# A change to a kernel

A Trainium2 kernel in Tile. Each change is traced through the code before it is run; then its result is given, and at the end why.

## The inputs

From the reference program:

~~~python
D_MODEL = 1024
BATCH = 1
SEQ = 1024
DEPTH = 1
EPS = 1e-6
Q_BLOCK = 128
H_A = 8
QK_NOPE = 128
QK_ROPE = 64
V_DIM = 128
Q_LORA = 256
KV_LORA = 128
ROPE_THETA = 10000.0
H_B = 16
KV_B = 4
GROUP = H_B // KV_B
HD_B = 64
WINDOW = 128
NUM_BUCKETS = 32
MAX_DISTANCE = 128
D_FF = 2816
CONV_W = 3
W_IN_SIZES = (Q_LORA, KV_LORA + QK_ROPE, H_B * HD_B, KV_B * HD_B, KV_B * HD_B, D_MODEL, D_MODEL)
W_IN_COLS = sum(W_IN_SIZES)
W_IN_SPLITS = tuple(int(s) for s in np.cumsum(W_IN_SIZES)[:-1])
kernel_name = "hybrid_mla_swa_gated_convffn_encoder"
_drawn_inputs = setup_inputs
def setup_inputs(seed: int = 0) -> dict:
    key = jax.random.key(seed)
    ks = jax.random.split(key, 20)
    f32 = jnp.float32
    L = DEPTH
    def nrm(k, shape, scale):
        return jax.random.normal(k, shape, f32) * scale
    def gain(k, shape):
        return 1.0 + 0.05 * jax.random.normal(k, shape, f32)
    return {
        "x": jax.random.normal(ks[0], (BATCH, SEQ, D_MODEL), f32),
        "positions": jnp.arange(SEQ, dtype=jnp.int32),
        "norm1_g": gain(ks[1], (L, D_MODEL)),
        "w_in": nrm(ks[2], (L, D_MODEL, W_IN_COLS), D_MODEL ** -0.5),
        "q_a_norm_g": gain(ks[3], (L, Q_LORA)),
        "w_q_b": nrm(ks[4], (L, Q_LORA, H_A * (QK_NOPE + QK_ROPE)), Q_LORA ** -0.5),
        "kv_a_norm_g": gain(ks[5], (L, KV_LORA)),
        "w_kv_b": nrm(ks[6], (L, KV_LORA, H_A * (QK_NOPE + V_DIM)), KV_LORA ** -0.5),
        "rel_bias": nrm(ks[7], (NUM_BUCKETS, H_B), 0.5),
        "sinks": nrm(ks[8], (L, H_B), 0.5),
        "w_out": nrm(ks[9], (L, D_MODEL, D_MODEL), D_MODEL ** -0.5),
        "norm2_g": gain(ks[10], (L, D_MODEL)),
        "w_up": nrm(ks[11], (L, D_MODEL, 2 * D_FF), D_MODEL ** -0.5),
        "conv_w": nrm(ks[12], (L, CONV_W, 2 * D_FF), CONV_W ** -0.5),
        "conv_b": nrm(ks[13], (L, 2 * D_FF), 0.02),
        "w_down": nrm(ks[14], (L, D_FF, D_MODEL), D_FF ** -0.5),
        "final_norm_g": gain(ks[15], (D_MODEL,)),
    }
def setup_inputs(seed=0):
    import zlib
    import numpy as np
    out = dict(_drawn_inputs(seed))
    spreads = {}
    factors = {'norm1_g': 6.766,
     'q_a_norm_g': 8.0,
     'kv_a_norm_g': 8.0,
     'sinks': 8.0,
     'conv_b': 22.712,
     'norm2_g': 8.0}
    for name, (base, spread) in spreads.items():
        noise = np.random.default_rng([zlib.crc32(name.encode()), seed]).standard_normal(out[name].shape)
        drawn = base * np.exp(spread * noise) if base else spread * noise
        out[name] = __import__('jax').numpy.asarray(drawn.astype(out[name].dtype))
    for name, factor in factors.items():
        out[name] = (out[name] * factor).astype(out[name].dtype)
    return out
~~~

## The kernel

This version passes the check below. Parts that the changes do not touch are left out, as marked.

~~~python
import math
from contextlib import ExitStack
import numpy as np
import concourse.bass as bass
import concourse.tile as tile
from concourse import mybir
from concourse._compat import with_exitstack
from concourse.masks import make_identity
F32 = mybir.dt.float32
BF16 = mybir.dt.bfloat16
F32R = mybir.dt.float32r
I32 = mybir.dt.int32
# ... lines 13 to 16 left out
P = 128
S = 1024
D = 1024
NT = S // P
KD = D // P
# ... lines 22 to 29 left out
KV_B = 4
HD_B = 64
# ... lines 32 to 35 left out
HQ = P // 2
BAND = HQ + 2 * WINDOW
LAT = Q_LORA + KV_LORA + ROPE
C_Q = LAT
C_K = C_Q + H_B * HD_B
C_V = C_K + KV_B * HD_B
C_GA = C_V + KV_B * HD_B
# ... lines 43 to 54 left out
SECOND = 'PE'.split()
FIRST = "PE Activation".split()
ORDER = 'b0 a0 d0 b1 a1 d1'.split()
# ... lines 58 to 64 left out
def f32(ap):
    return ap.bitcast(F32)
@with_exitstack
def encoder_layer(ctx, tc, x, positions, norm1_g, w_in, q_a_norm_g, w_q_b, kv_a_norm_g, w_kv_b,
# ... lines 69 to 74 left out
    wp = ctx.enter_context(tc.tile_pool(name="wp", bufs=1))
# ... lines 76 to 88 left out
    def weights(src, a, b, pool=None):
        raw = wp.tile([P, a, b], F32, tag="raw", bufs=2, name="raw")
        nc.sync.dma_start(raw, src)
        n = 4 if pool is None else 1
        hi = (pool or wp).tile([P, a, b], F32R, tag="whi", bufs=n, name="whi")
        lo = (pool or wp).tile([P, a, b], F32R, tag="wlo", bufs=n, name="wlo")
        nc.scalar.copy(hi, raw)
        for i in range(0, a, a // 2):
            q = slice(i, i + a // 2)
            nc.gpsimd.tensor_tensor(lo[:, q], raw[:, q], f32(hi[:, q]), op=ALU.subtract)
        return hi, lo
    def weights4(src, a, b, c):
        raw = wp.tile([P, a, b, c], F32, tag="raw", bufs=2, name="raw")
        for i in range(a):
            nc.sync.dma_start(raw[:, i], src[:, i])
        hi = wp.tile([P, a, b, c], F32R, tag="whi", bufs=4, name="whi")
        lo = wp.tile([P, a, b, c], F32R, tag="wlo", bufs=4, name="wlo")
        nc.scalar.copy(hi, raw)
        for i in range(a):
            nc.gpsimd.tensor_tensor(lo[:, i], raw[:, i], f32(hi[:, i]), op=ALU.subtract)
        return hi, lo
# ... lines 110 to 112 left out
    def split(hi, lo, src):
        nc.scalar.copy(hi, src)
        nc.vector.tensor_tensor(lo, src, f32(hi), op=ALU.subtract)
    def three(ps, terms):
        n = len(terms)
        for i, (a, b) in enumerate(terms):
            nc.tensor.matmul(ps, a, b, start=(i == 0), stop=(i == n - 1))
# ... lines 120 to 155 left out
    for j in range(2):
        ht_h.append(big([P, KD, 512], f"ht_h{j}"))
        ht_l.append(big([P, KD, 512], f"ht_l{j}"))
    with ExitStack() as p0:
        rp = p0.enter_context(tc.tile_pool(name="rp", bufs=1))
        ps = p0.enter_context(tc.tile_pool(name="ps0", bufs=1, space=PSUM))
# ... lines 162 to 164 left out
        def load_x(i):
            xts.append(rp.tile([P, D], F32, tag="xt", bufs=4, name="xt"))
            nc.sync.dma_start(xts[i], x[i * P:(i + 1) * P, :])
        def load_wl(j):
            raw = rp.tile([P, 2, LAT], F32, tag="wraw", bufs=4, padded_shape=[P, 2, 512], name="wlraw")
            nc.sync.dma_start(raw, w_in[2 * P * j:2 * P * (j + 1), :LAT].rearrange("(k p) c -> p k c", p=P))
            hi = rp.tile([P, 2, LAT], F32R, name=f"wlhi{j}")
            lo = rp.tile([P, 2, LAT], F32R, name=f"wllo{j}")
            wl.append((hi, lo, raw))
        def wl_hi(j, eng):
            hi, _, raw = wl[j]
            if eng is nc.scalar:
                eng.copy(hi, raw)
            else:
                eng.tensor_copy(hi, raw)
        def wl_lo(j, eng):
            hi, lo, raw = wl[j]
            eng.tensor_tensor(lo, raw, f32(hi), op=ALU.subtract)
        warm = ps.tile([P, 512], F32, tag="pj", bufs=4, name="warm")
        for _ in range(WARM):
# ... lines 185 to 204 left out
        def normed(i):
            xt = xts[i]
            for c in range(2 if i == 0 else 1):
                c = slice(c * 512, (c + 1) * 512) if i == 0 else slice(0, D)
                nc.vector.scalar_tensor_tensor(xt[:, c], xt[:, c], rs[i], n1row[:, c], op0=ALU.mult, op1=ALU.mult)
            pt = pts[i] = ps.tile([P, KD, P], F32, tag="pt", bufs=2, name="pt")
            for k in range(KD):
                nc.tensor.transpose(pt[:, k, :], xt[:, k * P:(k + 1) * P], ident)
        def parted(i):
            hf, tok = i // 4, slice(i % 4 * P, (i % 4 + 1) * P)
            split(ht_h[hf][:, :, tok], ht_l[hf][:, :, tok], pts.pop(i))
        pjs = {}
        def latents(i, ks=range(KD)):
            if i not in pjs:
                pjs[i] = ps.tile([P, 512], F32, tag="pj", bufs=4, name="pj")
            tok = slice(i % 4 * P, (i % 4 + 1) * P)
            for k in ks:
                wh, wlo = wl[k // 2][0][:, k % 2, :], wl[k // 2][1][:, k % 2, :]
                th, tl = ht_h[i // 4][:, k, tok], ht_l[i // 4][:, k, tok]
                for j, (a, b) in enumerate(((th, wh), (th, wlo), (tl, wh))):
# ... lines 225 to 252 left out
        for t in range(KD):
            if t < KD:
                tb_d[t] = dp.tile([2, HQ, TW], F32, name=f"tb_d{t}")
                nc.sync.dma_start(tb_d[t], tc_d[2 * t:2 * t + 2, None, :].broadcast_to([2, HQ, TW]))
        srow = row(rp, sinks, H_B, "srow")
        for j in range(2):
            rows = slice(j * HQ, (j + 1) * HQ)
# ... lines 260 to 266 left out
        def absorb_load():
            for src in (wq_v[:, 0, :, :NOPE], wq_v[:, 1, :, :NOPE], kv_w[:, :, :NOPE]):
                raw = rp.tile([P, H_A, NOPE], F32, tag="wraw", bufs=4, name="wqn")
                nc.sync.dma_start(raw, src)
                wqn.append(raw)
        def absorb_turn(h):
# ... lines 273 to 276 left out
            nc.scalar.copy(wt, pw[:, :3])
        def absorb(h):
            wt = wts.pop(h)
# ... lines 280 to 285 left out
        def rope_tables():
            pos_i = rp.tile([P, NT], I32, tag="wt", bufs=2, padded_shape=[P, 3 * P], name="pos_i")
# ... lines 288 to 298 left out
            nc.vector.tensor_scalar(kk, kk, MAGIC, None, op0=ALU.subtract)
            kh_ = rp.tile(shape, F32, name="kh_")
            nc.vector.tensor_scalar(kh_, kk, 1.0 / 4096.0, MAGIC, op0=ALU.mult, op1=ALU.add)
            nc.vector.tensor_scalar(kh_, kh_, MAGIC, 4096.0, op0=ALU.subtract, op1=ALU.mult)
            nc.vector.tensor_tensor(kk, kk, kh_, op=ALU.subtract)
# ... lines 304 to 311 left out
        def tile_step(i):
# ... lines 313 to 329 left out
            pj = pjs.pop(i)
# ... lines 331 to 342 left out
            if i >= NT - 2:
                j = slice(0, 4) if i == NT - 2 else slice(4, NT)
                kt1, kt2 = [rp.tile([P, 4, ROPE], F32, tag="jq", bufs=2, name="kt") for _ in range(2)]
# ... lines 346 to 365 left out
    def absorb_into(u, pair, pj):
        qs[u] = pair
        h, hf = u % H_A, u // H_A
        tok = slice(hf * 512, (hf + 1) * 512)
        terms = []
        for k in range(2):
            wh, wlo = [w[:, k, h % 4] for w in wqk[u // 4]]
            terms += [(wh, lt["h"][:, k, tok]), (wh, lt["l"][:, k, tok]), (wlo, lt["h"][:, k, tok])]
        three(pj, terms)
        split(pair[0], pair[1], pj)
    with ExitStack() as pa:
        ap_ = pa.enter_context(tc.tile_pool(name="ap_", bufs=1, reuse_waits="tile"))
        ps = pa.enter_context(tc.tile_pool(name="psA", bufs=1, space=PSUM, reuse_waits="tile"))
        def project(w, hf, post):
            hi, lo = w()
            pj = ps.tile([P, 512], F32, tag="pj", bufs=3, name="pj")
            tok = slice(hf * 512, (hf + 1) * 512)
            for k in range(KD):
                for j, (a, b) in enumerate(((hi, ht_h[hf]), (hi, ht_l[hf]), (lo, ht_h[hf]))):
# ... lines 385 to 389 left out
        def once(c0):
            got = []
            def w():
                if not got:
                    got.append(columns(w_in, c0, P))
# ... lines 395 to 397 left out
        def keys(g):
            w = once(C_K + g * HD_B)
            def post(pj, tok):
                if tok.start == 0:
                    for gg in (g, g + 1):
                        kws[gg] = [ap_.tile([P, S], F32R, tag="kw", bufs=4, name="kw") for _ in range(2)]
                for j in range(2):
                    kh, kl = kws[g + j]
                    a = slice(j * HD_B, (j + 1) * HD_B)
                    b = slice((1 - j) * HD_B, (2 - j) * HD_B)
                    nc.scalar.copy(kh[a, tok], pj[a, :])
                    nc.scalar.copy(kh[b, tok], pj[a, :])
                    nc.vector.tensor_tensor(kl[a, tok], pj[a, :], f32(kh[a, tok]), op=ALU.subtract)
                    nc.vector.tensor_tensor(kl[b, tok], pj[a, :], f32(kh[a, tok]), op=ALU.subtract)
            return [project(w, hf, post) for hf in range(2)]
        qss = {}
        def queries(t):
            w = once(C_Q + t * P)
            def post(pj, tok):
                hf = tok.start // 512
                qss[t, hf] = ap_.tile([P, 512 // HQ, 2, HQ], F32R, tag="qs", bufs=4, name="qs")
                for j in range(2):
                    q_ = qss[t, hf][:, :, j]
                    a = slice(j * HD_B, (j + 1) * HD_B)
                    b = slice((1 - j) * HD_B, (2 - j) * HD_B)
                    src = pj[a, :].rearrange("p (m c) -> p m c", c=HQ)
                    nc.scalar.mul(q_[a], src, HD_B ** -0.5)
                    nc.vector.scalar_tensor_tensor(q_[b], src, HD_B ** -0.5, f32(q_[a]),
                                                   op0=ALU.mult, op1=ALU.subtract)
            return [project(w, hf, post) for hf in range(2)]
        gts = {}
        def gates(t, name, c0):
            w = once(c0 + t * P)
            def post(pj, tok):
                hf = tok.start // 512
                g_ = ap_.tile([P, 512], F32, tag="g", bufs=6, name="g")
                gts[t, name, hf] = g_
                nc.vector.tensor_copy(g_, pj)
                if (name, hf) == ("a", 1):
                    for nm_, h_ in (("b", 0), ("b", 1), ("a", 0), ("a", 1)):
                        nc.scalar.activation(gts[t, nm_, h_], gts[t, nm_, h_], AF.Sigmoid)
                    for h_ in range(2):
                        nc.sync.dma_start(ga_d[t][:, h_ * 512:(h_ + 1) * 512], gts.pop((t, "a", h_)))
            return [project(w, hf, post) for hf in range(2)]
        ltiles = []
        def load_lt(n):
            while len(ltiles) < min(n, NT):
                lt_ = ap_.tile([P, c_kr], F32, tag="ob", bufs=3, padded_shape=[P, 512], name="ltile")
                nc.sync.dma_start(lt_, lat_d[len(ltiles)])
                ltiles.append(lt_)
        load_lt(1)
        vw = ap_.tile([P, NT, KV_B, 2 * HD_B], F32R, name="vw")
        def values():
            wv = [columns(w_in[4 * P * j:4 * P * (j + 1)], C_V, KV_B * HD_B) for j in range(2)]
            for i in range(NT):
                tok = slice(i % 4 * P, (i % 4 + 1) * P)
                pj = ps.tile([P, 512], F32, tag="pj", bufs=3, name="pv")
                pv = pj[:, :KV_B * HD_B]
                terms = []
                for k in range(KD):
                    wh, wlo = wv[k // 4][0][:, k % 4, :], wv[k // 4][1][:, k % 4, :]
                    th, tl = ht_h[i // 4][:, k, tok], ht_l[i // 4][:, k, tok]
                    terms += [(th, wh), (th, wlo), (tl, wh)]
                three(pv, terms)
                split(vw[:, i, :, :HD_B], vw[:, i, :, HD_B:], pv.rearrange("p (g d) -> p g d", d=HD_B))
                yield
        def rotated():
            wr = weights4(wq_v[:, :, :, NOPE:], 2, H_A, ROPE)
            def turn(*srcs):
                pt = ps.tile([P, 512], F32, tag="sc", bufs=2, name="ptq")
                for c, src in enumerate(srcs):
                    nc.tensor.transpose(pt[:, c * P:(c + 1) * P], src, ident)
                return pt.rearrange("p (c t) -> p c t", t=P)
            def turned_q(i, t1):
                pf = turn(*[t1[:, 2 * c:2 * c + 2] for c in range(4)])
                qt_ = ap_.tile([P, H_A, P], F32R, tag="qs", bufs=4, name="qt_")
                for j in range(2):
                    a = slice(j * ROPE, (j + 1) * ROPE)
                    b = slice((1 - j) * ROPE, (2 - j) * ROPE)
                    nc.scalar.copy(qt_[a, j::2], pf[a])
                    nc.vector.tensor_tensor(qt_[b, j::2], pf[a], f32(qt_[a, j::2]), op=ALU.subtract)
                nc.sync.dma_start(qr_d[i // 4][:, :, i % 4 * P:(i % 4 + 1) * P], f32(qt_))
            last = None
            parts = {}
            krr = ap_.tile([P, NT, 2, ROPE], F32, tag="qs", bufs=4, name="krr")
            for j in range(0, NT, 4):
                j = slice(j, j + 4)
                nc.gpsimd.tensor_copy(krr[:, j], kr[:, j, None, :].broadcast_to([P, 4, 2, ROPE]))
            def prep(i):
# ... lines 487 to 494 stand in the diff
                parts[i] = lh, ll
            prep(0)
            for i in range(NT):
                yield
                lh, ll = parts.pop(i)
                pj = ps.tile([P, 512], F32, tag="pj", bufs=3, name="pjr")
                pr = pj.rearrange("p (h c) -> p h c", c=ROPE)
                terms = []
                for k in range(2):
                    terms += [(lh[:, k], wr[0][:, k]), (lh[:, k], wr[1][:, k]), (ll[:, k], wr[0][:, k])]
                three(pr, terms)
                if i + 1 < NT:
                    prep(i + 1)
                if last is not None:
                    turned_q(i - 1, last)
                sh = [P, H_A, ROPE]
                t1 = ap_.tile(sh, F32, tag="g", bufs=6, name="t1")
                t2 = ap_.tile(sh, F32, tag="g", bufs=6, name="t2")
                hsh = [P, H_A, hr]
                rope(t1, pr, cosv[:, i, None, :].broadcast_to(hsh), sinv[:, i, None, :].broadcast_to(hsh), t1, t2)
                last = t1
            yield
            turned_q(NT - 1, last)
            yield
        def dense_start(j):
            if j == 1:
                for j in range(2):
                    lt[j] = big([P, H_A, 512], f"qr{j}")
                    for c in range(0, H_A, 2):
                        nc.sync.dma_start(f32(lt[j][:, c:c + 2]), qr_d[j][:, c:c + 2])
                return
            for nm_, d_ in (("h", lt_d[0]), ("l", lt_d[1])):
                lt[nm_] = big([P, 4, S], "lt_" + nm_)
                for c in range(4):
                    nc.sync.dma_start(f32(lt[nm_][:, c]), d_[:, c])
            return
            yield
        def absorb_early(u):
            raw = wp.tile([P, 2, 512], F32R, tag="raw", bufs=2, name="qearly")
            absorb_into(u, [raw[:, j] for j in range(2)], ps.tile([P, 512], F32, tag="pj", bufs=3, name="pje"))
            return
            yield
# ... lines 537 to 543 stand in the diff
                bt = bts[t] = ap_.tile([P, BAND], F32, tag="bt", bufs=2, name="bt")
                for j in range(2):
                    nc.sync.dma_start(bt[j * HQ:(j + 1) * HQ],
                                      bass.AP(tb_d[t].tensor, tb_d[t].offset + j * HQ * TW + P - 1,
                                              [[TW - 1, HQ], [1, BAND]]))
            bt = bts[t]
            flat = sts[t, n] = ap_.tile([P, 2 * BAND + 2], F32, tag="st", bufs=3, name="st")
            nm = cp.tile([P, 2], F32, tag="nm", bufs=4, name="nm")
            sm = cp.tile([P, 2], F32, tag="sm", bufs=4, name="sm")
            spans = []
            for e in range(2):
                q0 = (2 * n + e) * HQ
                k0, k1 = max(q0 - WINDOW, 0), min(q0 + HQ + WINDOW, S)
                a = 1 + e * BAND + k0 - q0 + WINDOW
                spans.append((k0, k1, a, a + k1 - k0, k0 - q0 + WINDOW))
            if n == 0:
                nc.gpsimd.memset(flat[:, 1 + BAND:1 + BAND + HQ], 0.0)
            if n == NT - 1:
                nc.gpsimd.memset(flat[:, 1 + BAND - HQ:1 + BAND], 0.0)
            ends = [spans[0][2] - 1, spans[1][3]]
            nc.gpsimd.tensor_copy(flat[:, ends[0]:ends[1] + 1:ends[1] - ends[0]],
                                  nsink[:, t:t + 1].broadcast_to([P, 2]))
            for e in range(2):
                k0, k1, a, b, c0 = spans[e]
                m = 2 * n + e
                sc = ps.tile([P, 512], F32, tag="sc", bufs=2, name="sc")
                q_ = qss[t, m // 8][:, m % 8].rearrange("p j q -> p (j q)")
                three(sc[:, :k1 - k0], [(q_, kws[g][0][:, k0:k1]), (q_, kws[g][1][:, k0:k1])])
                nc.vector.tensor_tensor_reduce(
                    out=flat[:, a:b], in0=sc[:, :k1 - k0], in1=bt[:, c0:c0 + k1 - k0], scale=-1.0,
                    scalar=nsink[:, t:t + 1], op0=ALU.add, op1=ALU.min, accum_out=nm[:, e:e + 1])
                ex = flat[:, a - 1:b] if e == 0 else flat[:, a:b + 1]
                nc.scalar.activation(ex, ex, AF.Exp, bias=nm[:, e:e + 1], scale=-1.0, accum_out=sm[:, e:e + 1])
            ri = cp.tile([P, 2], F32, tag="ri", bufs=4, name="ri")
            nc.vector.reciprocal(ri, sm)
            if 0 < n < NT - 1:
                pn = flat[:, 1:1 + 2 * BAND].rearrange("p (e c) -> p e c", e=2)
                nc.gpsimd.tensor_tensor(pn, pn, ri[:, :, None].broadcast_to([P, 2, BAND]), op=ALU.mult)
            else:
                for e in range(2):
# ... lines 584 to 595 stand in the diff
            lo, hi = int(n == 0), 4 - int(n == NT - 1)
# ... lines 597 to 614 stand in the diff
                obs[t, hf] = ap_.tile([P, 512], F32, tag="ob", bufs=3, name="ob")
# ... lines 616 to 631 stand in the diff
            for j in range(2):
                nc.vector.tensor_tensor(ob[j * HD_B:(j + 1) * HD_B, q0].rearrange("p (e q) -> p e q", q=HQ),
                                        pov[:HD_B, :, j], t2[:, :, j], op=ALU.add)
            if n == NT - 1:
                for hf in range(2):
                    ob = obs.pop((t, hf))
                    nc.vector.tensor_tensor(ob, ob, gts.pop((t, "b", hf)), op=ALU.mult)
                    nc.sync.dma_start(mb_d[t][:, hf * 512:(hf + 1) * 512], ob)
        def drain(gen):
            for _ in gen:
                pass
        rot = rotated()
        next(rot)
# ... lines 645 to 650 stand in the diff
        drain(q0_[0])
        s1(0, 0)
        drain(q0_[1])
        def steps():
            for t in range(KD):
                gb, ga = gates(t, "b", C_GB), gates(t, "a", C_GA)
                if t < KD - 1:
                    q_ = queries(t + 1)
                    gens = [gb[0], gb[1], ga[0], q_[0], ga[1], q_[1]]
                    total = 24
                    if t % 4 == 3:
                        gens += keys((t + 1) // 2)
                        total = 32
                else:
                    gens = [dict(b=gb, a=ga, d=[dense_start(0), dense_start(1)])[c][int(i)] for c, i in ORDER] + [absorb_early(u) for u in range(PRE)]
                    total = END
                chain_ = (None for gen in gens for _ in gen)
                done, pos = 0, 0
                for n in range(NT):
                    for stage in range(3):
                        if stage == 0:
                            if n + 1 < NT:
                                s1(t, n + 1)
                            elif t + 1 < KD:
                                s1(t + 1, 0)
                        elif stage == 1:
                            s2(t, n)
                        elif n > 0:
                            s3(t, n - 1)
# ... lines 680 to 689 stand in the diff
                    if n == NT - 1:
                        drain(chain_)
# ... lines 692 to 699 stand in the diff
                pass
        drain(todo)
        s3(KD - 1, NT - 1)
    ck.close()
    c1 = ExitStack()
    cc1 = c1.enter_context(tc.tile_pool(name="cc1", bufs=1, reuse_waits="tile"))
    def sub(eng, dst, a, b):
        eng.tensor_tensor(dst, a, b, op=ALU.subtract)
    def add(eng, dst, a, b):
        eng.tensor_tensor(dst, a, b, op=ALU.add)
    x2_d = [[dp.tile([P, 512], F32, name=f"x2_d{i}_{cf}") for cf in range(2)] for i in range(NT)]
    tiles = [(0, i) for i in range(NT)] + [(1, i) for i in (6, 7, 2, 3, 0, 4, 1, 5)]
    wos = {0: [], 1: []}
    mparts = {}
    def load_mixed(n):
        cf, i = tiles[n]
        if cf == 1 and n < NT + 2:
            return
        t = [cc1.tile([P, KD, P], F32R, tag="mh", bufs=5, name="mh") for _ in range(2)]
        mparts[i] = [[t[j][:, k] for k in range(KD)] for j in range(2)]
        for j in range(2):
            if i < 4:
                nc.sync.dma_start(f32(t[j]), mx_d[0][:, i, j])
                continue
            nc.sync.dma_start(f32(t[j][:, :KD - 1]), mx_d[1][:, i - 4, j, :KD - 1])
            if cf == 0:
                mparts[i][j][KD - 1] = late_mixed[j][:, (i - 4) * P:(i - 3) * P]
            else:
                nc.sync.dma_start(f32(t[j][:, KD - 1]), mx_l[:, i - 4, j])
    wo_raw = []
    late_mixed = []
    def out_product(n, py, xt):
        cf, i = tiles[n]
        cols = slice(cf * 512, (cf + 1) * 512)
        m = mparts[i]
        terms = []
        for j, (wh, wlo) in wos[cf]:
            for k in range(2):
                mh, ml = m[0][2 * j + k], m[1][2 * j + k]
                terms += [(mh, wh[:, k]), (mh, wlo[:, k]), (ml, wh[:, k])]
        three(py, terms)
        add(nc.vector, xt, py, xt)
        nc.sync.dma_start(x2_d[i][cf], xt)
    with ExitStack() as pb:
        bp = pb.enter_context(tc.tile_pool(name="bp", bufs=1, reuse_waits="tile"))
        ps = pb.enter_context(tc.tile_pool(name="psB", bufs=1, space=PSUM, reuse_waits="tile"))
        lt_h, lt_l = lt["h"], lt["l"]
        scale = 1.0 / math.sqrt(NOPE + ROPE)
        def absorbed(u):
            pair = [bp.tile([P, 512], F32R, tag="q", bufs=4, name="q") for _ in range(2)]
            absorb_into(u, pair, ps.tile([P, 512], F32, tag="pj", bufs=1, name="pjq"))
        pes = {}
        def scores(i):
            u, qt = i // 4, i % 4
            h, qr = u % H_A, lt[u // H_A]
            qh, ql = qs[u]
            q0 = slice(qt * P, (qt + 1) * P)
            sc = ps.tile([P, S], F32, tag="sc", bufs=2, name="sc")
            for kf in range(2):
                kc = slice(kf * 512, (kf + 1) * 512)
                three(sc[:, kc], [(qh[:, q0], lt_h[:, 2, kc]), (qh[:, q0], lt_l[:, 2, kc]), (ql[:, q0], lt_h[:, 2, kc]),
                                  (qr[:, h, q0], lt_h[:, 3, kc]), (qr[:, h, q0], lt_l[:, 3, kc])])
            nm = cp.tile([P, 1], F32, tag="nmb", bufs=4, name="nmb")
            nc.vector.tensor_reduce(nm, sc, axis=AX.X, op=ALU.max, negate=True)
            nms = cp.tile([P, 1], F32, tag="nms", bufs=4, name="nms")
            nc.vector.tensor_scalar(nms, nm, scale, None, op0=ALU.mult)
            sm = cp.tile([P, 1], F32, tag="smb", bufs=4, name="smb")
            pe = pes[i] = bp.tile([P, S], F32, tag="p", bufs=3, name="p")
            nc.scalar.activation(pe, sc, AF.Exp, bias=nms, scale=scale, accum_out=sm)
            ri = cp.tile([P, 1], F32, tag="rib", bufs=4, name="rib")
            nc.vector.reciprocal(ri, sm)
            nc.gpsimd.tensor_tensor(pe, pe, ri.broadcast_to([P, S]), op=ALU.mult)
        pT = {}
        def turned(i):
            u, qt = i // 4, i % 4
            pe = pes.pop(i)
            if qt == 0:
                pT[u] = [[bp.tile([P, 4, 512], F32R, tag="pT", bufs=4, name="pT") for _ in range(2)] for _ in range(2)]
            qq = slice(qt * P, (qt + 1) * P)
            for gk in range(2):
                pt = ps.tile([P, 4, P], F32, tag="pt", bufs=2, name="pt")
                for c in range(4):
                    kcol = (gk * 4 + c) * P
                    nc.tensor.transpose(pt[:, c, :], pe[:, kcol:kcol + P], ident)
                split(pT[u][0][gk][:, :, qq], pT[u][1][gk][:, :, qq], pt)
        ocs = {}
        def weighted(u):
            th, tl = pT.pop(u)
            po = ps.tile([P, 512], F32, tag="po", bufs=1, name="po")
            terms = []
            for gk in range(2):
                for c in range(4):
                    vh, vl = ct[0][:, gk * 4 + c, :], ct[1][:, gk * 4 + c, :]
                    terms += [(vh, th[gk][:, c, :]), (vh, tl[gk][:, c, :]), (vl, th[gk][:, c, :])]
            three(po, terms)
            oh_, ol_ = [bp.tile([P, 512], F32R, tag="oc", bufs=2, name="oc") for _ in range(2)]
            split(oh_, ol_, po)
            ocs[u] = oh_, ol_
        def mixed(u):
            h, hf = u % H_A, u // H_A
            tok = slice(hf * 512, (hf + 1) * 512)
            oh_, ol_ = ocs.pop(u)
            pj = ps.tile([P, 512], F32, tag="pj", bufs=1, name="pjo")
            wh, wlo = wv[0][:, h, :], wv[1][:, h, :]
            three(pj, [(wh, oh_), (wh, ol_), (wlo, oh_)])
# ... lines 805 to 809 left out
            if u == ni // 4 - 1:
                late_mixed.extend([cc1.tile([P, 512], F32R, tag="tt", bufs=2, name="late") for _ in range(2)])
                add(nc.vector, mbt, mbt, gat)
                nc.scalar.copy(late_mixed[0], mbt)
# ... lines 814 to 818 left out
            nc.scalar.copy(gat.bitcast(F32R), mbt)
            sub(nc.gpsimd, mbt.bitcast(F32R), mbt, gat)
            for j, src in enumerate((gat, mbt)):
# ... lines 822 to 829 left out
        split(ct[0], ct[1], cv)
        wvr = wp.tile([P, H_A, VD], F32, tag="raw", bufs=2, name="wvr")
        nc.sync.dma_start(wvr, kv_w[:, :, NOPE:])
        wv = [bp.tile([P, H_A, VD], F32R, name=f"wv{j}") for j in range(2)]
        nc.scalar.copy(wv[0], wvr)
        nc.gpsimd.tensor_tensor(wv[1], wvr, f32(wv[0]), op=ALU.subtract)
# ... lines 836 to 840 left out
            out_product(n, ps.tile([P, S], F32, tag="sc", bufs=2, name="pyb")[:, :512], xt)
            load_mixed(n + 2)
        for i in range(ni):
# ... lines 844 to 855 left out
            if i in (ni - 16, ni - 14, ni - 12, ni - 7):
                j = len(wos[0])
                wos[0].append((j, columns(w_out[2 * P * j:2 * P * (j + 1)], 0, 512)))
# ... lines 859 to 861 left out
            if i == ni - 1:
                for j in range(2):
                    wo_raw.append(wp.tile([P, 2, 512], F32, tag="raw", bufs=2, name="wo_raw"))
# ... lines 865 to 877 left out
    def operand(shape, src, eng):
        pair = ring[0] % 2
        ring[0] += 1
        t = wp.tile([P, 2] + shape, F32R, tag=("whi", "wlo")[pair], bufs=4, name="op")
        nc.scalar.copy(t[:, 0], src)
# ... lines 883 to 893 left out
                a = wp.tile([P, S], F32, tag="raw", bufs=2, name="ra")
                w = wp.tile([P, D], F32, tag="raw", bufs=2, name="rw")
            elif f == 1:
                a = wp.tile([P, S], F32, tag="whi", bufs=4, name="ra")
                w = wp.tile([P, D], F32, tag="wlo", bufs=4, name="rw")
            else:
                a = dpool["raw"].tile([P, S], F32, tag="ra", bufs=6, name="ra")
                w = dpool["raw"].tile([P, D], F32, tag="rw", bufs=6, name="rw")
# ... lines 902 to 906 left out
    def operand2(src, eng):
# ... lines 908 to 913 left out
        nc.scalar.copy(t[:, 0], src)
# ... lines 915 to 964 left out
    def preps(f):
# ... lines 966 to 973 left out
        if f == 0:
            wv_, sp_ = [dpool["xp"].tile([P, KD, P], F32, tag="xt", bufs=3, name="wu") for _ in range(2)]
# ... lines 976 to 1001 left out
    first = [0, 0, 1] + [0] * 5 + [1] * 6
    todo = (p for g in [(next(gens[f]) for f in first)] + gens[2:] for p in g)
    todo2 = (p for group in groups for p in preps2(group))
    ready = []
    def operand_next():
        p = next(todo, None)
        if p is not None:
            ready.append(p)
# ... lines 1010 to 1014 left out
        return ready.pop(0)
    bxs, byz = {}, {}
    c3 = ExitStack()
    ps = c3.enter_context(tc.tile_pool(name="psC", bufs=1, space=PSUM, reuse_waits="tile"))
    with ExitStack() as pc:
# ... lines 1020 to 1024 left out
        def second(i, xt, end=False):
# ... lines 1026 to 1030 left out
            pt = ps.tile([P, KD, P], F32, tag="pt", bufs=3, name="pt")
            for k in range(KD):
                nc.tensor.transpose(pt[:, k], hn[:, k * P:(k + 1) * P], ident)
            turns[i] = pt
            q = slice(i % 4 * P, (i % 4 + 1) * P)
            def put(c, src, eng):
                hi, lo = hs[c][:, 0, :, q], hs[c][:, 1, :, q]
                nc.scalar.copy(hi, src)
                sub(eng, lo, src, f32(hi))
# ... lines 1040 to 1042 left out
            if i < 4:
                put(B11, pt[:, :4], nc.vector)
                put(B21, pt[:, 4:], nc.vector)
            elif not end:
                put(B22, pt[:, 4:], nc.vector)
            if (i + 4) % NT not in turns:
                return
            p0, p1 = turns.pop(i % 4), turns.pop(i % 4 + 4)
            b11, b21, b12, b22 = p0[:, :4], p0[:, 4:], p1[:, :4], p1[:, 4:]
            c12 = part()
            nc.scalar.copy(c12, b12)
# ... lines 1054 to 1067 left out
        waiting = []
        xts = {}
        def load_x(n):
# ... lines 1071 to 1074 left out
            cols = slice(cf * 512, (cf + 1) * 512)
            nc.sync.dma_start(xt[:, cols], x[i * P:(i + 1) * P, cols])
        def late_weights():
            wo_late = hq.tile([P, 4, 2, 512], F32, tag="hs", bufs=3, name="wo_late")
            for j in (2, 3):
                wo_raw.append(wo_late[:, j])
                nc.sync.dma_start(wo_raw[j], w_out[2 * P * j:2 * P * (j + 1), 512:].rearrange("(k p) c -> p k c", p=P))
        def rest(n):
# ... lines 1083 to 1089 left out
            if n == NT - 1:
                n2row.append(row(cc, norm2_g, D, "n2row"))
            if n == NT:
                for j in range(4):
                    hi = wp.tile([P, 2, 512], F32R, tag="whi", bufs=4, name="whi")
                    lo = wp.tile([P, 2, 512], F32R, tag="wlo", bufs=4, name="wlo")
                    nc.scalar.copy(hi, wo_raw[j])
                    sub(nc.vector, lo, wo_raw[j], f32(hi))
                    wos[1].append((j, (hi, lo)))
                hs.extend([hq.tile([P, 2, 4, 512], F32R, tag="hs", bufs=3, name=f"hs{j}") for j in range(4, 7)])
            xt = xts.pop(n)
            out_product(n, ps.tile([P, 512], F32, tag="py", bufs=2, name="py"), xt[:, cf * 512:(cf + 1) * 512])
            if cf == 1:
                if waiting:
                    second(*waiting.pop())
                waiting.append((i, xt))
# ... lines 1106 to 1112 left out
        ready += [next(todo) for _ in range(3)]
        second(*waiting.pop(), True)
        for f in (0, 1):
            bxs[f] = ps.tile([P, 512], F32, tag="py", bufs=2, name="bx")
        byz[0] = ps.tile([P, 2, 512], F32, tag="pt", bufs=3, name="byz")
        for bank, j, c in ((bxs[0], 0, B11), (bxs[1], 1, B11), (byz[0][:, 0], 0, B21)):
            product(bank, ready.pop(j), c, True)
        ready += [next(todo) for _ in range(5)]
    c1.close()
    with ExitStack() as pd:
        dd = pd.enter_context(tc.tile_pool(name="dd", bufs=1, reuse_waits="tile"))
        dpool["dd"] = dd
        ready += [next(todo) for _ in range(LEAD - len(ready))]
        def conv(c, f):
            if f == NF - 1:
                t = wp.tile([P, S], F32, tag="whi", bufs=4, name="t")
# ... lines 1129 to 1136 left out
        def kept(bank):
            t = dd.tile([P, 512], F32, tag="k", bufs=4, name="k")
            nc.scalar.copy(t, bank)
            return t
        T0h, T1h = slice(0, 512), slice(512, S)
        def unit(f):
            if f not in bxs:
                bxs[f] = ps.tile([P, 512], F32, tag="py", bufs=2, name="bx")
                product(bxs[f], operand_next(), B11, True)
            if f not in byz:
                byz[f] = ps.tile([P, 2, 512], F32, tag="pt", bufs=3, name="byz")
                product(byz[f][:, 0], operand_next(), B21, True)
            bx, by, bz = bxs.pop(f), byz[f][:, 0], byz.pop(f)[:, 1]
# ... lines 1150 to 1164 left out
            nc.scalar.copy(cv[:, T0h], bx)
# ... lines 1166 to 1169 left out
            else:
                last_act.append(tg)
# ... lines 1172 to 1176 left out
    with ExitStack() as pe_:
        for name in ("op", "x2", "part", "raw"):
            dpool[name] = pe_.enter_context(tc.tile_pool(name="d_" + name, bufs=1, reuse_waits="tile"))
        ps = pe_.enter_context(tc.tile_pool(name="psE", bufs=1, space=PSUM, reuse_waits="tile"))
        next(todo2)
        x2 = [dpool["x2"].tile([P, D], F32, name=f"x2_{i}") for i in range(NT)]
        for _ in range(2):
# ... lines 1184 to 1189 left out
        late = {}
        halves = (slice(0, 512), slice(512, D))
        def finish_first(i, c):
            y = dpool["raw"].tile([P, D], F32, tag="ra", bufs=6, name="y")
            part, b = [cp.tile([P, 1], F32, tag=t_, bufs=4, name=t_) for t_ in ("ssr", "ssb")]
            nc.scalar.activation(y[:, halves[c]], x2[i][:, halves[c]], AF.Square, accum_out=part)
            nc.vector.tensor_scalar(b, part, 1.0 / D, EPS, op0=ALU.mult, op1=ALU.add)
            nc.gpsimd.tensor_tensor(x2[i][:, halves[c]], x2[i][:, halves[c]], fgrow[:, halves[c]], op=ALU.mult)
            late[i] = y, b
        def finish(i, c):
            y, b = late.pop(i)
            part = cp.tile([P, 1], F32, tag="ss", bufs=4, name="ss5")
            nc.scalar.activation(y[:, halves[c]], x2[i][:, halves[c]], AF.Square, accum_out=part)
# ... lines 1203 to 1206 left out
            nc.vector.scalar_tensor_tensor(y[:, halves[c]], x2[i][:, halves[c]], r2, fgrow[:, halves[c]],
                                           op0=ALU.mult, op1=ALU.mult)
            nc.scalar.mul(y[:, halves[1 - c]], x2[i][:, halves[1 - c]], r2)
# ... lines 1210 to 1212 left out
        for gi, group in enumerate(groups):
# ... lines 1214 to 1216 left out
            for bank, phase, outs in phases:
                up_ = phase in (0, 1, 3)
                opers = []
                for pair in group:
                    next(todo2, None)
                    opers.append(ready2.pop((phase, pair)))
# ... lines 1223 to 1225 left out
                for j, tp in turns_:
# ... lines 1227 to 1229 left out
                    tok = slice(tp * P, (tp + 1) * P)
                    for n, (l_, r_) in enumerate(((a[:, 0, tok], w[:, 0]), (a[:, 0, tok], w[:, 1]),
# ... lines 1232 to 1234 left out
                for tp in range(4):
                    b_ = banks[bank, tp]
                    i = outs[0] * 4 + tp
                    cols = slice(outs[1] * 512, (outs[1] + 1) * 512)
# ... lines 1239 to 1259 left out
def kernel(**inputs):
# ... lines 1261 to 1267 left out
    for name, a in given.items():
        arrays[f"in_{name}_dram"] = a
        args.append(nc.dram_tensor(f"in_{name}_dram", a.shape, mybir.dt.from_np(a.dtype), kind="ExternalInput").ap())
    for i, (shape, dtype) in enumerate(_OUTS):
        dt = mybir.dt.from_np(np.dtype(dtype))
        args.append(nc.dram_tensor(f"out_{i}_dram", shape, dt, kind="ExternalOutput").ap())
# ... lines 1274 to 1278 left out
~~~

## The check

Each version is built for the chip and then run in the instruction-level simulator with its race detector on. The run must end, and the outputs must be finite and agree with the reference within bounds. A version can fail by a data race, a semaphore race, a deadlock, NaN or inf, wrong values, a read of memory that it has not written, or a refusal by the build. The simulator fills memory that was never written with NaN and refuses most reads of bytes that still belong to an earlier tile. Tile gives a tile its slot at its first write; tiles of one tag take their slots in the order in which the code first writes them, while other ready work may be reordered; a deadlock over slots is found when the kernel is built. The race detector takes semaphore waits and drains, with what follows from them, as order. Queue order serves between TensorE's matmuls and transposes, except in the row-tile case below; on another engine it does not order a compute instruction's write after an earlier compute instruction's read, whatever the distance. It also counts as data races, when nothing orders them, two engines on one PSUM bank and 32-partition quadrant, reads included; two matmuls from different row tiles of one tiling mode into one bank and quadrant; and two Pool instructions in which different Q7 cores both read or both write the same 16 partitions, the cores being counted from each operand's start partition. A wait on an engine's compute instruction covers its earlier compute instructions. Most reads of SBUF or PSUM bytes last written under another tensor's name are refused, padding included.

## Change 1, to the kernel above

~~~diff
--- before.py
+++ after.py
@@ -487,8 +487,8 @@
                 tok = slice(i * P, (i + 1) * P)
                 load_lt(i + 3)
                 pq = turn(*[ltiles[i][:, c * P:(c + 1) * P] for c in range(3)], krr[:, i])
-                lh = ap_.tile([P, 4, P], F32R, tag="pth", bufs=2, name="lth")
-                ll = ap_.tile([P, 4, P], F32R, tag="ptl", bufs=2, name="ltl")
+                lh = ap_.tile([P, 4, P], F32R, tag="pth", bufs=2, padded_shape=[P, 6, P], name="lth")
+                ll = ap_.tile([P, 4, P], F32R, tag="ptl", bufs=2, padded_shape=[P, 6, P], name="ltl")
                 split(lh, ll, pq)
                 nc.sync.dma_start(lt_d[0][:, :, tok], f32(lh))
                 nc.sync.dma_start(lt_d[1][:, :, tok], f32(ll))
@@ -537,7 +537,6 @@
         bts = {}
         obs = {}
         sts = {}
-        pts_ = {}
         def s1(t, n):
             g = t // 2
             if n == 0:
@@ -584,12 +583,6 @@
                     _, _, a, b, _ = spans[e]
                     nc.gpsimd.tensor_tensor(flat[:, a:b], flat[:, a:b], ri[:, e:e + 1].broadcast_to([P, b - a]),
                                             op=ALU.mult)
-        vds = {}
-        def halves(g, u):
-            vd = vds[g, u] = ap_.tile([P, 2, 2, 2 * HD_B], F32R, tag="vd", bufs=4, name="vd")
-            for h in range(2):
-                for r in range(2):
-                    nc.gpsimd.tensor_copy(vd[r * HQ:(r + 1) * HQ, :, h], vw[h * HQ:(h + 1) * HQ, 2 * u:2 * u + 2, g])
         def s2(t, n):
             st = sts.pop((t, n))
             pt = ps.tile([P, 8, P], F32, tag="pt", bufs=1, name="ptw")
@@ -597,18 +590,13 @@
             for i, c in enumerate((0, 1, 3, 4, 2)):
                 if lo <= i < hi or i == 4:
                     nc.tensor.transpose(pt[:, i], st[:, 1 + c * P:1 + (c + 1) * P], ident)
-            pth = ap_.tile([P, 4, P], F32R, tag="pth", bufs=2, name="pth")
-            ptl = ap_.tile([P, 4, P], F32R, tag="ptl", bufs=2, name="ptl")
-            ptx = ap_.tile([P, 2, P], F32R, tag="ptx", bufs=2, name="ptx")
-            split(pth[:, lo:hi], ptl[:, lo:hi], pt[:, lo:hi])
-            for e in range(2):
-                if (e, n) not in ((0, NT - 1), (1, 0)):
-                    a, b = slice(e * HQ, (e + 1) * HQ), slice((1 - e) * HQ, (2 - e) * HQ)
-                    nc.scalar.copy(ptx[a, e], pt[a, 4])
-                    nc.vector.tensor_tensor(ptx[b, e], pt[a, 4], f32(ptx[a, e]), op=ALU.subtract)
-            pts_[t, n] = pth, ptl, ptx
+            pth, ptl = pths[n % 2]
+            split(pth[:, 1 + lo:1 + hi], ptl[:, 1 + lo:1 + hi], pt[:, lo:hi])
+            if n < NT - 1:
+                split(pth[:HQ, 0], ptl[:HQ, 0], pt[:HQ, 4])
+            if n > 0:
+                split(pth[HQ:, 5], ptl[HQ:, 5], pt[HQ:, 4])
         def s3(t, n):
-            pth, ptl, ptx = pts_.pop((t, n))
             g = t // 2
             hf, nn = n // 4, n % 4
             if nn == 0:
@@ -616,16 +604,11 @@
             ob = obs[t, hf]
             q0 = slice(nn * P, (nn + 1) * P)
             po = ps.tile([P, 512], F32, tag="po", bufs=1, name="po")
-            both, first, second = slice(0, 2 * P), slice(0, P), slice(P, 2 * P)
-            terms = [(both, vw[:, n, g, :], w[:, 1:3]) for w in (pth, ptl)]
-            if n > 0:
-                terms += [(first, vw[:, n - 1, g, :], w[:, 0]) for w in (pth, ptl)]
-                terms.append((second, vds[g, (n - 1) // 2][:, (n - 1) % 2, 1], ptx[:, 1]))
-            if n < NT - 1:
-                terms += [(second, vw[:, n + 1, g, :], w[:, 3]) for w in (pth, ptl)]
-                terms.append((first, vds[g, (n + 1) // 2][:, (n + 1) % 2, 0], ptx[:, 0]))
-            for i, (to, v, w) in enumerate(terms):
-                nc.tensor.matmul(po[:, to], v, w, start=i == 0, stop=i == len(terms) - 1)
+            terms = []
+            for c in range(max(n - 1, 0), min(n + 2, NT)):
+                blocks = [slice(1, 6, 4), slice(2, 4), slice(0, 5, 4)][c - n + 1]
+                terms += [(vw[:, c, g, :], w[:, blocks]) for w in pths[n % 2]]
+            three(po[:, :2 * P], terms)
             pov = po[:, :2 * P].rearrange("p (e j q) -> p e j q", j=2, q=HQ)
             t2 = ap_.tile([HD_B, 2, 2, HQ], F32, tag="t2", bufs=2, name="t2")
             nc.scalar.copy(t2, pov[HD_B:])
@@ -645,6 +628,10 @@
         for _ in values():
             next(rot, None)
         drain(rot)
+        pths = [[ap_.tile([P, 6, P], F32R, tag=t, bufs=2, name=t) for t in ("pth", "ptl")] for _ in range(2)]
+        for w in pths[0] + pths[1]:
+            nc.gpsimd.memset(f32(w[HQ:, 0]), 0.0)
+            nc.gpsimd.memset(f32(w[:HQ, 5]), 0.0)
         for gen in keys(0):
             drain(gen)
         q0_ = queries(0)
@@ -680,10 +667,6 @@
                         elif t > 0:
                             s3(t - 1, NT - 1)
                         pos += 1
-                        if stage == 2:
-                            late = t * NT + n - NT - 4
-                            if late >= 0 and late % 2 == 0 and late % (2 * NT) < NT and late // (2 * NT) < KV_B - 1:
-                                halves(late // (2 * NT) + 1, late % (2 * NT) // 2)
                         while done < math.ceil(total * pos / 24):
                             next(chain_, None)
                             done += 1
@@ -692,8 +675,6 @@
                     if (t, n) == (KD - 1, ABS):
                         wqk[0] = absorbing(0)
                     yield t, n
-        for u in range(NT // 2):
-            halves(0, u)
         todo = steps()
         with tc.manual_schedule(engines={mybir.EngineType.PE}):
             while next(todo) != (KD - 1, MANUAL):
~~~

### Trace

1. The diff by hunk.
 - `prep`: `lth`/`ltl` (tags `pth`, `ptl`, bufs 2) get `padded_shape=[P, 6, P]`.
 - `pts_` is dropped.
 - `halves` and `vds` (tag `vd`) are dropped; these were Pool copies of `vw`.
 - `s2`: three fresh tiles become `pths[n % 2]`, written in blocks 0 to 5; tag `ptx` goes.
 - `s3`: the matmuls become up to six, each over `po[:, :2 * P]`, with block slices.
 - After `drain(rot)`: four persistent `[P, 6, P]` tiles, with eight Pool memsets.
 - In `steps`: the late `halves` calls and the opening four go.

2. What do the blocks hold? BAND = 64 + 256 = 320, so `flat` carries 640 columns, or five chunks of 128. For tile n, span e=0 starts at key 128n-128. Chunk 0 is key tile n-1, chunk 1 is tile n, and the first 64 columns of chunk 2 are the first half of tile n+1. Span e=1 starts at key 128n-64, so the last 64 columns of chunk 2 are the second half of tile n-1. Chunk 3 is tile n and chunk 4 is tile n+1. The order `(0, 1, 3, 4, 2)` puts these in `pt[:, 0..4]`, the mixed chunk at index 4.

3. Does the write in `s2` match the read in `s3`? `pth[:, 1 + lo:1 + hi]` gives block 1 = (e0, n-1), 2 = (e0, n), 3 = (e1, n), 4 = (e1, n+1). `pth[:HQ, 0]` is e0 of the first half of tile n+1, and `pth[HQ:, 5]` is e1 of the second half of tile n-1; both keep their partitions. In `s3`, c = n-1 takes `slice(1, 6, 4)`, blocks 1 and 5, which is e0 and e1. c = n takes blocks 2 and 3. c = n+1 takes `slice(0, 5, 4)`, blocks 0 and 4. Each pair lands as e0 then e1 in the 256 columns of `po`, matching `pov`'s `(e j q)`. The mapping is right, and the missing halves are zeros.

4. Are the ends safe?
 - n=0: lo=1 and hi=4, so blocks 2 to 4 and block 0's low half are written. The range of c is 0 to 1, reading 2, 3 and 0, 4. Blocks 1 and 5 are not read.
 - n=3: all six blocks are written and read.
 - n=7: hi=3, so blocks 1 to 3 and block 5's high half are written; c is 6 and 7, reading 1, 5, 2, 3. Blocks 0 and 4 are not read.
 No stale value from n-2 enters.

5. Are the unwritten halves ever NaN? `memset(f32(w[HQ:, 0]), 0.0)` and `memset(f32(w[:HQ, 5]), 0.0)` run over all four tiles. Later writes touch only `[:HQ, 0]` and `[HQ:, 5]`, so the zeros persist over all t. Every byte read has a writer under the same tile, and `vw` is filled by `values()` first. This closes.

6. Could `s2` overwrite what an `s3` still needs? The stage order is `s1(n+1)`, `s2(n)`, `s3(n-1)`. `s2(t, 2)` writes `pths[0]`, last read by `s3(t, 0)`, issued at n=1 stage 2. Across t: `s2(t+1, 0)` writes `pths[0]` after `s3(t, 6)`; `s3(t, 7)` reads `pths[1]` at n=0 stage 2, before `s2(t+1, 1)`. The final `s3(KD - 1, NT - 1)` reads `pths[1]` after all writes. The code order is correct, and Tile tracks the write-after-read on one tile, so a wait from PE to ScalarE and VectorE exists.

7. Slots: can the persistent tiles deadlock? Tag `pth` has two slots, used by eight `lth` tiles whose users are all issued by `drain(rot)`. Then two `pth` tiles take the slots in memset order and no later printed code asks for that tag; `ptl` is alike. Under manual PE order, `s3` waits on splits that wait on earlier PE work. No cycle appears. The old `lth` readers (VectorE, PE and DMA) release the slot before the first memset.

8. Could ScalarE's first write to block 2, which the Pool memset does not overlap, run ahead of the old `lth` readers? The slot belongs to the new tile only once the old tile is released, and Tile generates every wait. `flat` shows the same mixture: Pool writes its ends, VectorE its middle. Nothing printed escapes tracking.

9. Space: pth and ptl grow by 4 × 1024 B; `ptx` returns 2 × 1024 B and `vd` 4 × 2048 B. The pool shrinks by 6 KiB.

10. Legality. The memsets are SBUF-only on Pool, starting at partitions 64 and 0, with 64 partitions. The moving operand has two runs of 128 floats, step 512 elements, partitions from dim 0; N = 256 fits one bank. `split(pth[HQ:, 5], ...)` has output and both inputs at partition 64, with one input from PSUM, as the Trainium skill's PSUM page permits. F32R bytes are written through an F32 view, as the DMA into `f32(lt[nm_][:, c])` also does before a matmul.

11. PSUM. `pt` is 4 KiB, with blocks 0 to 3 in one bank and block 4 in the next. ScalarE copies `pt[HQ:, 4]` and VectorE reads `pt[:HQ, 4]`: quadrants 2, 3 against 0, 1, which the Trainium skill's PSUM page says do not collide; same-bank pairs of two engines within one tile are ordered by Tile anyway. In `po`, the first matmul starts the group over all 256 columns and the rest accumulate over the same region, one group in the bank.

12. Pool cores: the half-partition memsets start at 64, after full-partition `tensor_tensor` work. Different cores could be counted on partitions 64 to 127, so is there an order? The removed `halves` wrote `vd` from start partition 64 amid full-width `flat` work with no data dependency. That passing version therefore needed Tile's own waits for such pairs, and the memsets are traced through the same hook. A small doubt stays, since the builder's rule is not printed.

13. Dropped names: `pts_`, `vds` and the function `halves` have no remaining printed use; the later `halves = (slice...)` is a fresh binding. `pths` is bound before the first `s2`. Removed Pool work only read `vw`, so no wait that others rely on goes with it.

14. Weighing: no fault is found. The riskiest new access is `s3`'s read of the zeroed halves and reused blocks of `pths[n % 2]`; it is closed by the memsets after `drain(rot)` and the `s2(n)` then `s3(n-1)` order. The forecast is a pass, with the Pool core ordering as the residual risk.

Verdict before the run: it passes the check (chance of passing: 88 in 100).

### Result

The version passed the check.

## Why change 1 passed

A near version deadlocked:

~~~text
DeadlockException: Deadlock detected!
Tile raw_1770 (needed by I-1771, InstDMACopy from kernel.py::91) is waiting for a slot of tag 'raw' (without tag= or offset=, a tile's tag is its name) of pool 'wp' (bufs=2); all of that tag's slots are held by raw_1513, raw_1621.
Tile whi_1515 (needed by I-1517, InstTensorCopy from kernel.py::95) is waiting for a slot of tag 'whi' (without tag= or offset=, a tile's tag is its name) of pool 'wp' (bufs=4); all of that tag's slots are held by whi_1438, whi_896, whi_921, whi_928.
[cut]
~~~

From that version to this one:

~~~diff
--- before.py
+++ after.py
@@ -584,8 +584,4 @@
                     nc.gpsimd.tensor_tensor(flat[:, a:b], flat[:, a:b], ri[:, e:e + 1].broadcast_to([P, b - a]),
                                             op=ALU.mult)
-        pths = [[ap_.tile([P, 6, P], F32R, tag=t, bufs=2, name=t) for t in ("pth", "ptl")] for _ in range(2)]
-        for w in pths[0] + pths[1]:
-            nc.gpsimd.memset(f32(w[HQ:, 0]), 0.0)
-            nc.gpsimd.memset(f32(w[:HQ, 5]), 0.0)
         def s2(t, n):
             st = sts.pop((t, n))
@@ -633,4 +629,8 @@
             next(rot, None)
         drain(rot)
+        pths = [[ap_.tile([P, 6, P], F32R, tag=t, bufs=2, name=t) for t in ("pth", "ptl")] for _ in range(2)]
+        for w in pths[0] + pths[1]:
+            nc.gpsimd.memset(f32(w[HQ:, 0]), 0.0)
+            nc.gpsimd.memset(f32(w[:HQ, 5]), 0.0)
         for gen in keys(0):
             drain(gen)
~~~

Tags `pth` and `ptl` have `bufs=2`, and `pths` takes both slots of each for four tiles that stay in use through the last `s3`. `prep` takes the same tags for `lth` and `ltl`, eight times. This is safe only if every `lth` and `ltl` is written and released before the `pths` tiles hold both slots of its tag. The `pths` block placed after `drain(rot)` ensures that: by then the code has issued all eight `prep` calls and every use of their tiles.

The rule, from the stated Tile behaviour, is that a slot is given at first write and tiles of one tag are first written in code order. In the near version the same block stood before `def s2`, ahead of `rot = rotated()` and `next(rot)`. The four `pths` tiles were therefore written first and held both slots, while their last readers come long after `prep(0)`, which needed a slot.

The printed part of the message names only `raw` and `whi`: `raw_1770` and `whi_1515` wait for slots. These are likely victims, held up behind the stalled `rotated()` work. The `pth` wait is not printed and is likely in the cut part. The only lines that differ are the moved block, so its position decides the case.

The block arithmetic also holds: blocks 0 and 5 get their unwritten halves from the memsets, and the end tiles do not read their unwritten blocks.

On a chip. No chip run of this version is shown, and a pass in the simulator leaves that open.

The trace in hindsight. The forecast was right. Step 7 decided it: the `lth` users are all issued by `drain(rot)`, and only then do two `pth` tiles take the slots. The near version confirms that this order matters.

Step 10 is false at "step 512 elements" for one of the three slices: `slice(2, 4)` steps 128; the other two step 512. Step 13 is false at "Removed Pool work only read `vw`": `halves` also wrote `vd`, whose matmul readers went too. Step 1 misplaces "the opening four": that loop stood after the body of `steps`, before `todo = steps()`.

Step 12 rested on a guess about Tile's waits between Pool instructions; the run settles that no such race was reported, though not which wait did it. Steps 7 and 13 cover printed code only. The space sum recounts to a 6 KiB reduction.

To carry over. When per-iteration tiles become persistent ones that fill all slots of a shared tag, check that every other tile of that tag is first written earlier in code order than the persistent tiles' first write, with no use that depends on that write, or is first written after the persistent tiles' last use.
